# A change to a kernel

A Trainium2 kernel in Tile. Each change is traced through the code before it is run; then its result is given, and at the end why.

## The inputs

From the reference program:

~~~python
D_MODEL = 1024
BATCH = 1
SEQ = 256
DEPTH = 1
N_META = 16
DN_HEADS = 4
DN_HEAD_DIM = 128
DN_WIDTH = DN_HEADS * DN_HEAD_DIM
DN_CONV = 4
DN_CHUNK = 64
SB_HEADS = 8
SB_HEAD_DIM = 64
SB_WIDTH = SB_HEADS * SB_HEAD_DIM
SB_BLOCK = 128
N_BRANCH = 2
IN_COLS = 4 * DN_WIDTH + 2 * DN_HEADS + 3 * SB_WIDTH + N_BRANCH * D_MODEL
SPLIT_POINTS = [3 * DN_WIDTH, 4 * DN_WIDTH, 4 * DN_WIDTH + DN_HEADS, 4 * DN_WIDTH + 2 * DN_HEADS,
                4 * DN_WIDTH + 2 * DN_HEADS + 3 * SB_WIDTH]
COL_DN_V0 = 2 * DN_WIDTH
COL_SB_V0 = 4 * DN_WIDTH + 2 * DN_HEADS + 2 * SB_WIDTH
N_GROUPS = 4
EXPERTS_PER_GROUP = 8
TOP_K_IN_GROUP = 2
EXPERT_FF = 256
DEEPNORM_ALPHA = (2.0 * DEPTH) ** 0.25
DEEPNORM_BETA = (8.0 * DEPTH) ** -0.25
LN_EPS = 1e-5
RMS_EPS = 1e-6
kernel_name = "hybrid_gdn_stickbreak_hiermoe_block"
~~~

The reference program's inputs, by name, type and shape:

~~~text
x: float32 [1, 256, 1024]
meta_tokens: float32 [16, 1024]
ln_emb_g: float32 [1024]
ln_emb_b: float32 [1024]
w_in: float32 [1, 1024, 5640]
b_gate: float32 [1, 2, 1024]
dn_conv_w: float32 [1, 4, 1536]
dn_a_log: float32 [1, 4]
dn_dt_bias: float32 [1, 4]
dn_norm_g: float32 [1, 128]
w_branch_dn: float32 [1, 512, 1024]
w_branch_sb: float32 [1, 512, 1024]
w_out: float32 [1, 1024, 1024]
ln1_g: float32 [1, 1024]
ln1_b: float32 [1, 1024]
router_group_w: float32 [1, 1024, 4]
router_group_b: float32 [1, 4]
router_expert_w: float32 [1, 4, 1024, 8]
router_expert_b: float32 [1, 4, 8]
expert_w_gate: float32 [1, 4, 8, 1024, 256]
expert_w_up: float32 [1, 4, 8, 1024, 256]
expert_w_down: float32 [1, 4, 8, 256, 1024]
ln2_g: float32 [1, 1024]
ln2_b: float32 [1, 1024]
~~~

## The kernel

This version passes the check below. Parts that the changes do not touch are left out, as marked.

~~~python
from contextlib import ExitStack
import concourse.bass as bass
import concourse.tile as tile
from concourse import mybir
from concourse._compat import with_exitstack
F32 = mybir.dt.float32
F32R = mybir.dt.float32r
BF16 = mybir.dt.bfloat16
I32 = mybir.dt.int32
U32 = mybir.dt.uint32
AF = mybir.ActivationFunctionType
ALU = mybir.AluOpType
AX = mybir.AxisListType
PSUM = bass.MemoryType.PSUM
P = 128
D = 1024
KT = 8
NM = 16
NT = 256
L = NM + NT
HD = 4
HS = 8
NG = 4
EG = 8
# ... lines 25 to 30 stand in the diff
WB = 3
WR = 3
DVE_SUB = (6, 8, 10)
NW1 = 10
POOL_SUB = (1, 3)
POOL_ADD = ()
RT_AT = 2
XR_AT = (0, 6)
NW2 = 12
LN_EPS = 1e-5
RMS_EPS = 1e-6
ALPHA = 2.0 ** 0.25
NEG = -1.0e30
def f32(ap):
    return ap.bitcast(F32)
def bc(ap, shape):
    return ap.broadcast_to(shape)
def weave(fill, *chains):
    done = [0.0] * len(chains)
    live = [True] * len(chains)
    for _ in fill:
        for i, (g, n) in enumerate(chains):
            done[i] += n
            while live[i] and done[i] >= 1.0:
                done[i] -= 1.0
                live[i] = next(g, "end") != "end"
def drain(g):
    for _ in g:
        pass
@with_exitstack
def block_kernel(ctx: ExitStack, tc: tile.TileContext, io, out, dbg=None):
    nc = tc.nc
    V, A, G, T, S = nc.vector, nc.scalar, nc.gpsimd, nc.tensor, nc.sync
    ctx.enter_context(tc.manual_schedule(engines={mybir.EngineType.Pool}))
    A.preload_act_table_set("silu_and_others")
    const = ctx.enter_context(tc.tile_pool(name="const", bufs=1))
    psp_cm = tc.tile_pool(name="psp", bufs=1, space=PSUM)
    psp = psp_cm.__enter__()
    PB = {"acc": 2, "gd": 3, "sb": 3}
    def ps(tag, name):
        return psp.tile([P, 512], F32, tag=tag, bufs=PB[tag], name=name)
    def v4(t):
        return t.rearrange("p (h t) -> p h t", h=HD)
    late_cm = tc.tile_pool(name="late", bufs=1)
    lt = ctx.enter_context(late_cm)
    rg = ctx.enter_context(tc.tile_pool(name="rg", bufs=1, reuse_waits="tile"))
    br_cm = tc.tile_pool(name="br", bufs=1)
# ... lines 78 to 81 left out
    glp = ctx.enter_context(tc.tile_pool(name="glp", bufs=1, side="right", reuse_waits="tile"))
    x0_cm = tc.tile_pool(name="x0", bufs=1)
    x0 = x0_cm.__enter__()
    hx = pools["hx"].tile([P, 2048], F32, name="h1", tag="rd", bufs=1).rearrange("p (t d) -> p t d", t=2)
# ... lines 86 to 108 left out
    G.affine_select(ident, ident, pattern=[[-1, P]], compare_op=ALU.not_equal, fill=1.0, base=0, channel_multiplier=1)
    one1 = const.tile([P, 1], F32, name="one1")
    V.memset(one1, 1.0)
    half = ht.tile([P, HD], F32, name="half")
    V.memset(half, 0.5)
# ... lines 114 to 117 left out
    G.affine_select(le, le, pattern=[[1, P]], compare_op=ALU.is_ge, fill=0.0, base=0, channel_multiplier=-1)
    gt = ht.tile([P, P], F32, name="gt")
    G.memset(gt, 1.0)
    G.affine_select(gt, gt, pattern=[[-1, P]], compare_op=ALU.is_gt, fill=0.0, base=0, channel_multiplier=1)
    ones = ht.tile([P, P], F32, name="ones")
    G.memset(ones, 1.0)
    def same(t, b, n):
        t = t.rearrange("p (r j) -> p r j", j=b)
        G.affine_select(t, t, pattern=[[-b, n // b], [0, b]], compare_op=ALU.is_ge, fill=0.0, base=0, channel_multiplier=1)
        G.affine_select(t, t, pattern=[[b, n // b], [0, b]], compare_op=ALU.is_ge, fill=0.0, base=b - 1, channel_multiplier=-1)
# ... lines 128 to 158 left out
    A.copy(cols, ptr[:, :NROW])
# ... lines 160 to 166 left out
    for k in range(KT):
        pt = ps("gd" if k % 2 else "sb", f"pt{k}")
        for xa, n, c0 in ((xt[0], P, NM), (xm, NM, 0), (xt[1], P, NM + P)):
            T.transpose(pt[:, c0:c0 + n], xa[:n, k * P:(k + 1) * P], ident[:n, :n])
# ... lines 171 to 174 left out
        else:
            V.tensor_scalar(hf, pt[:, :L], gcol(k), bcol(k), op0=ALU.mult, op1=ALU.add)
            A.copy(hTh[:, k, :], hf)
        V.tensor_sub(hTl[:, k, :], hf, f32(hTh[:, k, :]))
    x0_cm.__exit__(None, None, None)
    gs_cm = tc.tile_pool(name="gs", bufs=1, reuse_waits="tile")
    mx = gs_cm.__enter__()
    wring = []
    def load_split(src, name, pool=None, bufs=WB, sub=None):
        a, b = src.shape[1:]
        wring.append(name)
        raw = lt.tile([P, 1024], F32, name=f"wr_{name}", tag=f"wr{len(wring) % WR}").rearrange("p (a b) -> p a b", a=a)
        both = (pool or rg).tile([P, 2048], F32R, name=f"ws_{name}", tag="rd", bufs=bufs)
        wh, wl = (both[:, i * 1024:(i + 1) * 1024].rearrange("p (a b) -> p a b", a=a) for i in range(2))
        S.dma_start(raw, src)
        A.copy(wh, raw)
        (sub or V).tensor_sub(wl, raw, f32(wh))
        return wh, wl
    def mm3(pt, lh, ll, rh, rl, first, last):
        T.matmul(pt, lh, rh, start=first, stop=False)
        T.matmul(pt, lh, rl, start=False, stop=False)
        T.matmul(pt, ll, rh, start=False, stop=last)
    w_in = io["w_in"].rearrange("(k p) c -> p k c", p=P)
    todo, split = [], []
    def columns(c0, n, n0, use):
        todo.extend((c0 + j * P, n0, use, j) for j in range(n // P))
# ... lines 201 to 218 left out
    idb = const.tile([P, P], BF16, name="idb")
# ... lines 220 to 224 left out
    def masks():
        G.memset(hsel, 1.0)
        G.affine_select(hsel, hsel, pattern=[[-16, HD]], compare_op=ALU.is_ge, fill=0.0, base=0, channel_multiplier=1)
        G.affine_select(hsel, hsel, pattern=[[16, HD]], compare_op=ALU.is_ge, fill=0.0, base=15, channel_multiplier=-1)
# ... lines 229 to 233 left out
        G.tensor_copy(idb, ident)
        G.tensor_scalar(negu, gt, NEG, None, op0=ALU.mult)
# ... lines 236 to 238 left out
        for b, m in off.items():
            v, o = (t.rearrange("p (r c j) -> p r c j", c=2, j=b // 2) for t in (m, ones))
            G.affine_select(v, o, pattern=[[b, P // b], [256, 2], [0, b // 2]], compare_op=ALU.is_ge, fill=0.0, base=b // 2 - 1 - 256, channel_multiplier=-1)
            if b < P:
                G.affine_select(v, v, pattern=[[-b, P // b], [0, 2], [0, b // 2]], compare_op=ALU.is_ge, fill=0.0, base=0, channel_multiplier=1)
# ... lines 244 to 246 left out
        G.affine_select(n2, n2, pattern=[[-1, P]], compare_op=ALU.not_equal, fill=1.0, base=0, channel_multiplier=1)
# ... lines 248 to 260 left out
    zT = mx.tile([P, 4, NT], F32, name="zT")
# ... lines 262 to 264 left out
    odT = [br.tile([P, HD, NT], F32R, name=f"od{n}") for n in "hl"]
    sqT = mx.tile([P, 4, NT], F32, name="sqT")
# ... lines 267 to 271 left out
    osT = [br.tile([P, 4, NT], F32R, name=f"os{n}") for n in "hl"]
# ... lines 273 to 276 left out
    def sq_use(pt, j):
        A.copy(sqT[:, j, :], pt[:, NM:L])
    def sk_use(pt, j):
        A.copy(skT[:, j, :], pt[:, :L])
    def sv_use(pt, j):
        t = mx.tile([P, L], F32, name=f"svT{j}", tag="svT", bufs=2)
        A.copy(t, pt[:, :L])
        pt2 = ps("sb", f"psv{j}")
        for i, (n, c0) in enumerate(((P, NM), (P, NM + P), (NM, 0))):
            T.transpose(pt2[:n, i * P:(i + 1) * P], t[:, c0:c0 + n], ident)
        cs = slice(j * P, (j + 1) * P)
        for i in range(2):
            A.copy(sv[i][:, cs], pt2[:, i * P:(i + 1) * P])
            A.copy(svm[i][32 * i:32 * i + NM, cs], pt2[:NM, 2 * P:3 * P])
    gate = br.tile([P, 16, NT], F32, name="gate")
# ... lines 292 to 313 left out
    baT = mx.tile([8, 64 + NT], F32, name="baT")
    A.copy(baT[:, 64:], pba[:8, NM:L])
    A.copy(baT[:, :64].rearrange("p (h t) -> p h t", h=HD), bc(pba[:8, None, :NM], [8, HD, NM]))
# ... lines 317 to 326 left out
    V.tensor_add(aa[:, :8].rearrange("p (c h) -> p c h", c=2), pb2[:, :, 4:], bc(dtb[:, None, :], [P, 2, HD]))
# ... lines 328 to 330 left out
    V.tensor_mul(jm, jm, bc(hsel[:, None, :], [64, 2, HD]))
    V.tensor_reduce(bb[:64, 8:9], jm[:, 0, :], axis=AX.X, op=ALU.add)
    V.tensor_reduce(aa[:64, 8:9], jm[:, 1, :], axis=AX.X, op=ALU.add)
# ... lines 334 to 341 left out
    def gating():
# ... lines 343 to 345 left out
        V.tensor_copy(xin[:, 2, :8].rearrange("p (c h) -> p c h", c=2), bc(alog[:, None, :], [P, 2, HD]))
# ... lines 347 to 349 left out
        V.tensor_reduce(xin[:64, 2, 8:9], je, axis=AX.X, op=ALU.add)
# ... lines 351 to 364 left out
        V.scalar_tensor_tensor(poly, poly, 1.0, zz, op0=ALU.add, op1=ALU.mult)
        V.tensor_scalar_mul(poly, poly, 2.0)
        V.scalar_tensor_tensor(poly, aa, 0.0, poly, op0=ALU.max, op1=ALU.add)
# ... lines 368 to 376 left out
    def invert(n, nh, mtf, name, box):
        bufs = 1 if n == 64 else 2
        def pst(nm):
            return ps("gd", f"{nm}{name}")[:n, :nh * n].rearrange("p (h t) -> p h t", h=nh)
        def level(b):
            mb = mx.tile([n, nh, n], F32R, name=f"mb{b}{name}", tag=f"mb{n}", bufs=2 * bufs)
            G.tensor_tensor(mb, mtf, bc(off[b][:n, None, :n], [n, nh, n]), op=ALU.mult)
# ... lines 384 to 386 left out
        V.tensor_mul(pT, mtf, bc(n2[:n, None, :n], [n, nh, n]))
# ... lines 388 to 390 left out
        A.copy(pN, p0)
# ... lines 392 to 394 left out
        while b <= top:
# ... lines 396 to 400 left out
            A.copy(xo, px)
            py = pst(f"y{b}")
            for h in range(nh):
                T.matmul(py[:, h, :], pT[:, h, :], xo[:, h, :], start=True, stop=True)
# ... lines 405 to 407 left out
            V.tensor_sub(pN, f32(pN), py)
# ... lines 409 to 416 left out
        V.tensor_sub(xo, bc(ident[:n, None, :n], [n, nh, n]), pe_)
# ... lines 418 to 427 left out
    def meta(box):
# ... lines 429 to 437 left out
        G.tensor_tensor(vsm, ssm, half[:64, :1], op=ALU.pow)
# ... lines 439 to 445 left out
        V.tensor_scalar(coef4, hsel, coefm, None, op0=ALU.mult)
# ... lines 447 to 472 left out
        A.copy(vpm, pv[:64, :P])
# ... lines 474 to 477 left out
        A.copy(St.rearrange("p h t -> p (h t)"), pS)
        box.append(St)
        yield
    def local(c, box):
        tok = slice(NM + c * P, NM + (c + 1) * P)
        Aall = mx.tile([P, HD, P], F32, name=f"Aall{c}", tag="gtmp", bufs=2)
        gc = gg[:, 4 * c:4 * c + 4]
        V.tensor_mul(Aall, bc(gt[:, None, :], [P, HD, P]), bc(gc[:, :, None], [P, HD, P]))
        pD = v4(ps("gd", f"pD{c}"))
        for h in range(HD):
            T.matmul(pD[:, h, :], Aall[:, h, :], le, start=True, stop=False)
            T.matmul(pD[:, h, :], idb, negu, start=False, stop=True)
# ... lines 490 to 492 left out
        V.tensor_mul(Es, E, bc(lt_[:, None, :], [P, HD, P]))
# ... lines 494 to 501 left out
        if c == 0:
            kd = mx.tile([P, HD, P], F32, name=f"kd{c}")
            V.tensor_mul(kd, pk, bc(esuf(c)[:, :, None], [P, HD, P]))
# ... lines 505 to 509 left out
        G.tensor_tensor(vs, ssk[:, :HD], half[:, :HD], op=ALU.pow)
# ... lines 511 to 517 left out
        V.tensor_add(mtf, mtf, bc(ident[:, None, :], [P, HD, P]))
# ... lines 519 to 529 left out
        V.tensor_scalar(rq, rq, RMS_EPS, float(P), op0=ALU.add, op1=ALU.mult)
        G.tensor_tensor(rq, rq, mhalf, op=ALU.pow)
# ... lines 532 to 536 left out
        V.tensor_mul(vsc, pv, bc(vs[:, :, None], [P, HD, P]))
# ... lines 538 to 543 left out
    def scan_state(c, st, box):
        kd, rq, s, tT, vsc, QL = box[0]
        St = st[-1]
        tok = slice(NM + c * P, NM + (c + 1) * P)
# ... lines 548 to 557 left out
        V.tensor_mul(vt, pvp, bc(s[:, :, None], [P, HD, P]))
# ... lines 559 to 584 left out
        G.tensor_tensor(sso, sso, mhalf, op=ALU.pow)
# ... lines 586 to 592 left out
        of = mx.tile([P, HD, P], F32, name=f"of{c}", tag="gtmp", bufs=2)
        V.tensor_mul(of, poT, zT[:, :, c * P:(c + 1) * P])
        A.copy(odT[0][:, :, c * P:(c + 1) * P], of)
# ... lines 596 to 600 left out
        live = [a, b]
# ... lines 602 to 614 left out
    def stick_breaking():
        for j in range(4):
            po = ps("sb", f"po{j}")
            for e in range(2):
                h = 2 * j + e
                r = slice(64 * e, 64 * e + 64)
                pz = ps("sb", f"pz{h}")
                for c, (c0, n) in enumerate(((0, N0), (N0, N1))):
                    T.matmul(pz[:, c0:c0 + n], sqT[r, j, c * P:(c + 1) * P], skT[r, j, :n], start=True, stop=False)
                    T.matmul(pz[:, c0 + n - P:c0 + n], idb, negm, start=False, stop=True)
# ... lines 625 to 628 left out
                for c0, n in ((0, N0), (N0, N1)):
                    k_ = kp[:, c0:c0 + n][:, ::-1]
                    V.tensor_tensor_scan(k_, k_, bc(one1, [P, n]), 1.0, op0=ALU.mult, op1=ALU.mult)
                    V.tensor_mul(sg[:, c0 + NM:c0 + n - 1], sg[:, c0 + NM:c0 + n - 1], kp[:, c0 + NM + 1:c0 + n])
# ... lines 633 to 637 left out
                for i, c0 in enumerate((NM, N0 + NM, N0 + NM + P)):
                    T.transpose(pw[:, i * P:(i + 1) * P], sg[:, c0:c0 + P], ident)
                T.transpose(pw[:64, 3 * P:4 * P], wm, ident)
                wT = mx.tile([P, 3, P], F32, name=f"wT{h}", tag="wT", bufs=2)
                A.copy(wT.rearrange("p a b -> p (a b)"), pw[:, :3 * P])
                wTm = mx.tile([64, P], F32, name=f"wTm{h}", tag="wTm", bufs=2)
                V.tensor_copy(wTm, pw[:64, 3 * P:4 * P])
                hc = slice(64 * h, 64 * h + 64)
                T.matmul(po[r, :P], sv[0][:, hc], wT[:, 0, :], start=True, stop=False)
                T.matmul(po[r, :P], svm[0][:, hc], wTm, start=False, stop=True)
                T.matmul(po[r, P:NT], sv[0][:, hc], wT[:, 1, :], start=True, stop=False)
                T.matmul(po[r, P:NT], sv[1][:, hc], wT[:, 2, :], start=False, stop=False)
                T.matmul(po[r, P:NT], svm[1][:, hc], wTm, start=False, stop=True)
                yield
            osf = mx.tile([P, NT], F32, name=f"osf{j}", tag="osf", bufs=2)
            A.copy(osf, po[:, :NT])
            A.copy(osT[0][:, j, :], osf)
# ... lines 655 to 657 left out
    def parameter_rows():
# ... lines 659 to 664 left out
        for i in (0, 32):
            G.affine_select(self_, self_, pattern=[[-1, 24]], compare_op=ALU.not_equal, fill=1.0, base=-i, channel_multiplier=1)
        for i, v in ((40, ALPHA), (32, 1.0), (8, ALPHA)):
            G.affine_select(asc, asc, pattern=[[0, 1]], compare_op=ALU.is_ge, fill=v, base=-i, channel_multiplier=1)
        for i, nm in enumerate(("ln1_g", "ln1_b", "ln2_g", "ln2_b", "ln_emb_g", "ln_emb_b")):
            for r in (0, 32):
                S.dma_start(lnr[r + 4 * i:r + 4 * i + 4, :], io[nm].rearrange("(n c) -> n c", n=4))
        V.tensor_scalar(lnr, lnr, asc, None, op0=ALU.mult)
        A.copy(sel, self_)
        A.copy(RB[:24], lnr[:24])
        A.copy(lnh[32:], lnr[32:])
        V.tensor_sub(RB[32:], lnr[32:], f32(lnh[32:]))
    def row(pt, i, n, start, stop):
        for q in range(2):
            c = 4 * i + 2 * n + q
            T.matmul(pt[:, q * NT:(q + 1) * NT], bc(sel[:, c:c + 1], [56, P]), RB, start=start, stop=stop)
# ... lines 681 to 687 left out
    wr = glp.tile([P, 512], F32, name="wr", tag="gl", bufs=1)[:, :KT * (NG + NE)].rearrange("p (k c) -> p k c", k=KT)
    S.dma_start(wr[:, :, :NG], io["router_group_w"].rearrange("(k p) c -> p k c", p=P))
    for g in range(NG):
        S.dma_start(wr[:, :, NG + g * EG:NG + (g + 1) * EG], io["router_expert_w"][g].rearrange("(k p) e -> p k e", p=P))
# ... lines 692 to 698 left out
    raw = {}
# ... lines 700 to 702 left out
    taken = {"gu": 0, "rd": 0}
    def unit(tag, name):
        order = gu_order if tag == "gu" else dn_order
        k = order[taken[tag] % len(order)]
        taken[tag] += 1
        return pools[k].tile([P, 4096 if tag == "gu" else 2048], F32, name=name, tag=tag, bufs=order.count(k))
    def load_gu(*es):
        for e in es:
            if e < NE:
                raw[e] = [unit("gu", f"gu{e}").rearrange("p (a k f) -> p a k f", a=2, k=KT), None]
                for a_, nm in enumerate(("expert_w_gate", "expert_w_up")):
                    S.dma_start(raw[e][0][:, a_], io[nm][e].rearrange("(p k) f -> p k f", k=KT))
    def load_dn(*es):
        for e in es:
            if e < NE:
                raw[e][1] = unit("rd", f"dn{e}").rearrange("p (r d) -> p r d", r=2)
                S.dma_start(raw[e][1], io["expert_w_down"][e].rearrange("(p r) d -> p r d", r=2))
# ... lines 720 to 722 left out
    mgT = [tl.tile([P, KT, NT], F32R, name=f"mg{n}") for n in "hl"]
# ... lines 724 to 743 left out
    def router():
# ... lines 745 to 751 left out
        A.copy(ln1c, plc[:, :2 * KT])
        for i, (o, c) in enumerate(((wrb, KT), (wr, 0))):
            G.tensor_tensor(o, wr, bc(ln1c[:, c:c + KT][:, :, None], [P, KT, NG + NE]), op=ALU.mult)
            V.tensor_reduce(wrk[:, i, :], o.rearrange("p k c -> p c k"), axis=AX.X, op=ALU.add)
        pws = ps("gd", "pws")[:, :2 * (NG + NE)].rearrange("p (i c) -> p i c", i=2)
        T.matmul(pws, bc(one1, [P, P]), wrk, start=True, stop=True)
        V.tensor_add(bias, bias, pws[:, 0, :])
        V.tensor_copy(wsum, pws[:, 1, :])
    def residual(n):
        for i, op in ((4, ALU.mult), (5, ALU.add)):
            pt = ps("gd", f"pem{i}{n}")
            row(pt, i, n, True, True)
            gb = tl.tile([P, 512], F32, name=f"gb{i}{n}", tag="gbr", bufs=2)
            A.copy(gb, pt)
# ... lines 766 to 768 left out
    for f in range(0, KT, 2):
        ws = [(weights(f), odT), (weights(f + 1), osT)]
        for j in range(2):
            cs = slice(j * P, (j + 1) * P)
            pts = []
            for b, ((wh, wl), o_) in enumerate(ws):
                pt = ps("acc" if b else "sb", f"pbr{f + j}_{b}")
                for k in range(4):
                    mm3(pt[:, :NT], wh[:, k, cs], wl[:, k, cs], o_[0][:, k, :], o_[1][:, k, :], k == 0, k == 3)
                pts.append(pt)
            t0 = tl.tile([P, NT], F32, name=f"m0{f + j}", tag="m0", bufs=2)
            t1 = tl.tile([P, NT], F32, name=f"m1{f + j}", tag="m1", bufs=2)
            V.tensor_mul(t0, pts[0][:, :NT], gate[:, f + j, :])
            V.tensor_mul(t1, pts[1][:, :NT], gate[:, 8 + f + j, :])
            (G if f + j in POOL_ADD else V).tensor_tensor(t0, t0, t1, op=ALU.add)
            A.copy(mgT[0][:, f + j, :], t0)
# ... lines 785 to 790 left out
    xn_cm = tc.tile_pool(name="xn", bufs=1, reuse_waits="tile")
    xn = ctx.enter_context(xn_cm)
# ... lines 793 to 796 left out
    hv = [h1[t].rearrange("p (q k) -> p k q", k=KT) for t in range(2)]
    st1 = [keep.tile([P, 2, 6], F32, name=f"st1{i}") for i in range(2)]
    xnh, xnl = [], []
    spill = nc.dram_tensor("spill", (NT, D), F32).ap()
    def logits_half(t, n):
        pt = ps("sb", f"h1T{t}{n}")
# ... lines 803 to 805 left out
        for i, cp in enumerate((V.tensor_copy, A.copy)):
            cp(h1T[:, 2 * i:2 * i + 2, :], pt[:, i * NT:(i + 1) * NT].rearrange("p (k t) -> p k t", k=2))
        plg = plgs[t]
        for k in range(4):
            T.matmul(plg, h1T[:, k, :], wr[:, 4 * n + k, :], start=n + k == 0, stop=n == 1 and k == 3)
    def scale_residual(t):
        G.tensor_tensor(h1[t], h1[t], g1s, op=ALU.mult)
    def logits(t, pool):
# ... lines 814 to 823 left out
        A.activation(h1[t], h1[t], AF.Identity, bias=nmr, scale=r)
        for l_, n in ((xnh, "h"), (xnl, "l")):
            l_.append(pool.tile([P, 1024], F32R, name=f"xn{n}{t}", tag=f"xn{t}{n}").rearrange("p (k q) -> p k q", k=KT))
        A.dma_start(spill[t * P:(t + 1) * P, :], h1[t])
        A.copy(xnh[t], hv[t])
        G.tensor_sub(xnl[t], hv[t], f32(xnh[t]))
    desc = keep.tile([P, EG], F32, name="desc")
    G.iota(desc, [[-1, EG]], base=EG, channel_multiplier=0, allow_small_or_imprecise_dtypes=True)
# ... lines 832 to 834 left out
    def route(t):
        def s_(name, n=NG * EG):
            return keep.tile([P, n], F32, name=f"{name}{t}", tag=f"r{name}", bufs=1)
        gl, el = lg[:, t, :NG], lg[:, t, NG:].rearrange("p (g e) -> p g e", g=NG)
        v3 = lambda x: x.rearrange("p (g e) -> p g e", g=NG)
        d3 = bc(desc[:, None, :], [P, NG, EG])
        x3 = lambda m: bc(m[:, :, None], [P, NG, EG])
        V.tensor_reduce(gm[:, t, :], gl, axis=AX.X, op=ALU.max)
        a, b, og = s_("ga", NG), s_("gb", 1), s_("go", NG)
        V.scalar_tensor_tensor(a, gl, gm[:, t, :], desc[:, :NG], op0=ALU.is_equal, op1=ALU.mult)
        V.tensor_reduce(b, a, axis=AX.X, op=ALU.max)
        V.tensor_scalar(og, a, b, None, op0=ALU.is_equal)
        x, ms = el, []
        for i in range(2):
            m, a, b, o = s_(f"m{i}", NG), s_("a"), s_("b", NG), s_("o")
            V.tensor_reduce(m, x, axis=AX.X, op=ALU.max)
            V.tensor_tensor(v3(a), x, x3(m), op=ALU.is_equal)
            V.tensor_tensor(v3(a), v3(a), d3, op=ALU.mult)
            V.tensor_reduce(b, v3(a), axis=AX.X, op=ALU.max)
            V.tensor_tensor(v3(o), v3(a), x3(b), op=ALU.is_equal)
# ... lines 855 to 862 left out
        V.tensor_reduce(dm[:, t, :], ms[0], axis=AX.X, op=ALU.add)
    plgs = [ps("gd", f"plg{t}")[:, :NG + NE] for t in range(2)]
    for n in range(2):
        pts = [ps("acc", f"pw{n}_{t}") for t in range(2)]
        ns = slice(n * 512, (n + 1) * 512)
        if n:
            ws = [weights(12)] + [load_split(*stream[13 + i], wo, 3, G if 13 + i in POOL_SUB else V) for i in range(3)]
            load_gu(0, 1, 2, 3)
            load_dn(0, 1, 2)
            g1s = f32(lt.tile([P, 1024], F32R, name="g1s", tag="wr0"))
            for i in range(2):
                pt = ps("sb", f"pg1s{i}")
                row(pt, 0, i, True, True)
                A.copy(g1s[:, i * 512:(i + 1) * 512], pt)
        steps = [(t, i) for t in range(2) for i in range(4)] if n else [(t, i) for i in range(4) for t in range(2)]
        for t, i in steps:
            wh, wl = ws[i] if n else weights(8 + i)
            ts_ = slice(t * P, (t + 1) * P)
            for k in range(2):
                kk = 2 * i + k
                mm3(pts[t], mgT[0][:, kk, ts_], mgT[1][:, kk, ts_], wh[:, k, :], wl[:, k, :], kk == 0, kk == KT - 1)
            if i == 3:
                V.scalar_tensor_tensor(h1[t][:, ns], h1[t][:, ns], ALPHA, pts[t], op0=ALU.mult, op1=ALU.add)
                V.bn_stats(st1[t][:, n, :], h1[t][:, ns])
                if n == 0:
                    logits_half(t, 0)
                elif t == 0:
                    logits(t, xn)
    wo_cm.__exit__(None, None, None)
    mo = ctx.enter_context(tc.tile_pool(name="mo", bufs=1, reuse_waits="tile"))
    rt_cm = tc.tile_pool(name="rt", bufs=1, reuse_waits="tile")
    rt = rt_cm.__enter__()
    oneb = rt.tile([P, P], BF16, name="oneb")
    G.memset(oneb, 1.0)
    offs = rt.tile([P, 1 + NE], F32, name="offs")
    G.memset(offs[:, 0:1], 1.0)
    iot = rt.tile([P, NSLOT], F32, name="iot")
    G.iota(iot, [[1, NSLOT]], base=1, channel_multiplier=0, allow_small_or_imprecise_dtypes=True)
    logits(1, xn)
    tl_cm.__exit__(None, None, None)
    psp_cm.__exit__(None, None, None)
    pools["ee"] = ctx.enter_context(tc.tile_pool(name="ee", bufs=1, side="right", reuse_waits="tile"))
    load_dn(3)
    load_gu(4, 5)
    load_dn(4, 5)
    psm = ctx.enter_context(tc.tile_pool(name="psm", bufs=1, space=PSUM, reuse_waits="tile"))
# ... lines 909 to 917 stand in the diff
        for _ in range(n):
            T.matmul(pwm[:src.shape[1], :P], src, ident, start=True, stop=True)
    warm_up(lg.rearrange("p t c -> p (t c)"), NW1, "pwm1")
    def r2(name, n=1):
        return rt.tile([P, 2, n], F32, name=name)
    pr = pm("y", "pr")
    T.matmul(pr[:, :NE], ltb, asb[:, 0, :], start=True, stop=True)
    T.matmul(pr[:, NE:2 * NE], oneb, asb[:, 0, :], start=True, stop=False)
    T.matmul(pr[:, NE:2 * NE], ltb, asb[:, 1, :], start=False, stop=True)
    T.matmul(pr[:, 2 * NE:3 * NE], oneb, asb[:, 0, :], start=True, stop=False)
    T.matmul(pr[:, 2 * NE:3 * NE], oneb, asb[:, 1, :], start=False, stop=True)
    rkc = rt.tile([P, 3, NE], F32, name="rkc")
    V.tensor_scalar_min(rkc[:, 2, :], pr[:, 2 * NE:3 * NE], float(CAP))
    V.tensor_copy(rkc[:, :2, :].rearrange("p a e -> p (a e)"), pr[:, :2 * NE])
    warm_up(rkc.rearrange("p a e -> p (a e)"), NW2, "pwm2")
    rk = rkc[:, :2, :]
    cnt = rt.tile([1, NE], F32, name="cnt")
    A.copy(cnt, pr[:1, 2 * NE:3 * NE])
    V.tensor_tensor_scan(offs[:, 1:], bc(one1, [P, NE]), rkc[:, 2, :], 1.0, op0=ALU.mult, op1=ALU.add)
    pos = rt.tile([P, 2, NE], F32, name="pos")
    V.tensor_add(pos, rk, bc(offs[:, None, :NE], [P, 2, NE]))
    V.scalar_tensor_tensor(pos, rk, float(CAP), pos, op0=ALU.is_lt, op1=ALU.mult)
    q2, psel = rt.tile([P, 2, 2, NE], F32, name="q2"), rt.tile([P, 2, 2], F32, name="psel")
    V.tensor_mul(q2, AA, bc(pos[:, None, :, :], [P, 2, 2, NE]))
    V.tensor_reduce(psel, q2, axis=AX.X, op=ALU.add)
    xp = ctx.enter_context(tc.tile_pool(name="xp", bufs=1, side="right", reuse_waits="tile"))
    XS = xp.tile([P, KT, NSLOT + CAP], F32, name="XS")
    XA = f32(lt.tile([P, 1024], F32R, name="XA", tag="wr2").rearrange("p (k s) -> p k s", k=KT))
    S2 = lt.tile([P, 1024], F32R, name="S2", tag="wr1").rearrange("p (t s) -> p t s", t=2)
    S1 = [S2[:, t, :] for t in range(2)]
    px = {}
    def gather(c, k, tag):
        pt = px[c, k] = pm(tag, f"px{c}{k}").rearrange("p (k s) -> p k s", k=2)
        for i in range(2):
            for t in range(2):
                s_ = S1[t][:, c * NT:(c + 1) * NT]
                T.matmul(pt[:, i, :], xnh[t][:, k + i, :], s_, start=t == 0, stop=False)
                T.matmul(pt[:, i, :], xnl[t][:, k + i, :], s_, start=False, stop=t == 1)
    def affine(dst, src, k, eng):
        if eng is A:
            A.activation(dst, src, AF.Identity, bias=b1[:, k:k + 1], scale=g1[:, k:k + 1])
        else:
            eng.tensor_scalar(dst, src, g1[:, k:k + 1], b1[:, k:k + 1], op0=ALU.mult, op1=ALU.add)
    for c in range(2):
        cs_ = slice(c * NT, (c + 1) * NT)
        for t in range(2):
            s_ = S1[t][:, cs_]
            V.tensor_scalar(s_, iot[:, cs_], psel[:, 0, t:t + 1], None, op0=ALU.is_equal)
            V.scalar_tensor_tensor(s_, iot[:, cs_], psel[:, 1, t:t + 1], f32(s_), op0=ALU.is_equal, op1=ALU.add)
        for k in range(0, KT, 2):
            gather(c, k, ("g", "g", "t", "y")[k // 2] if c else f"y{k // 4}{k // 2 % 2}")
            if c == 0:
                for i in range(2):
                    affine(XA[:, k + i, :], px[c, k][:, i, :2 * CAP], k + i, A if i else V)
# ... lines 972 to 994 stand in the diff
    V.scalar_tensor_tensor(t0, rk, 1.0, asb, op0=ALU.add, op1=ALU.mult)
    V.tensor_scalar_add(mrk, t0, -1.0)
    rkT = mo.tile([NE, NT], BF16, name="rkT")
    ge, gp = r2("ge", NG), r2("gp")
    V.tensor_sub(ge, gl, bc(gm, [P, 2, NG]))
    A.activation(ge, ge, AF.Sigmoid, scale=-1.0)
    V.reciprocal(ge, ge)
    V.tensor_scalar_add(ge, ge, -1.0)
    V.tensor_reduce(gp, ge, axis=AX.X, op=ALU.add)
    V.reciprocal(gp, gp)
    CW = []
    for i in range(2):
        w_ = r2(f"w{i}")
        A.activation(w_, dm, AF.Sigmoid, scale=(1.0, -1.0)[i])
        V.tensor_mul(w_, w_, gp)
        c = mo.tile([P, 2, NE], F32, name=f"cw{i}")
        V.tensor_mul(c, AA[:, i], bc(w_, [P, 2, NE]))
        CW.append(c)
    A.activation(rt.tile([P, 2, 1], F32, name="warmed"), dm, AF.Silu)
# ... lines 1014 to 1027 stand in the diff
    hd = []
    occ = mo.tile([P, 1], F32, name="occ")
# ... lines 1030 to 1051 stand in the diff
        prk = pm("t", "prk")
# ... lines 1053 to 1087 stand in the diff
    def overflow(t, hT, ow):
        S.dma_start(ow[:, :1024], spill[t * P:(t + 1) * P, :])
        for k4 in range(2):
            pt = pm("g", f"opt{t}{k4}")
            for k in range(4):
                T.transpose(pt[:, k * P:(k + 1) * P], ow[:, :1024].rearrange("p (q k) -> p k q", k=KT)[:, 4 * k4 + k, :], ident)
            for k in range(4):
                affine(hT[:, 4 * k4 + k, :], pt[:, k * P:(k + 1) * P], 4 * k4 + k, V)
        with tc.For_i(0, NE, 1) as e:
            one = bass.ds(e, 1)
            V.tensor_copy(occ, cov[:, t, one])
            og = pm("g", f"og{t}")
            for k2 in range(0, KT, 2):
                ogu = ow[:, :1024].rearrange("p (i k f) -> p i k f", k=2, i=2)
                for i, nm in enumerate(("expert_w_gate", "expert_w_up")):
                    S.dma_start(ogu[:, i], io[nm][one].rearrange("o (p k) f -> p (o k) f", k=KT)[:, k2:k2 + 2, :])
                for k in range(2):
                    T.matmul(og, hT[:, k2 + k, :], ogu[:, :, k, :], start=k2 + k == 0, stop=k2 + k == KT - 1)
            oo = f32(xn.tile([P, 1024], F32R, name=f"oh{t}", tag="xn0h"))[:, :512]
            oh = oo[:, :FF]
            A.activation(oh, og[:, :FF], AF.Silu)
            V.scalar_tensor_tensor(oh, og[:, FF:], occ, oh, op0=ALU.mult, op1=ALU.mult)
            pt = pm("t", f"ot{t}")
            for r in range(2):
                T.transpose(pt[:, r * P:(r + 1) * P], oh.rearrange("p (q r) -> p r q", r=2)[:, r, :], ident)
            oT = oo[:, FF:].rearrange("p (a b) -> p a b", a=2)
            A.copy(oT.rearrange("p a b -> p (a b)"), pt[:, :NT])
            for n in range(2):
                cs_ = slice(n * 512, (n + 1) * 512)
                odn = ow[:, 1024:].rearrange("p (r d) -> p r d", r=2)
                S.dma_start(odn, io["expert_w_down"][one].rearrange("o (p r) d -> p (o r) d", r=2)[:, :, cs_])
                for r in range(2):
                    T.matmul(y[t][n], oT[:, r, :], odn[:, r, :], start=False, stop=False)
    G.memset(XS[:, :, NSLOT:], 0.0)
# ... lines 1122 to 1171 stand in the diff
        for t in range(2):
            V.bn_stats(st2[t][:, n, :], y[t][n])
    mv2, nm2, rs2, nr2 = (const.tile([P, 2, w], F32, name=f"{n}2") for n, w in (("mv", 2), ("nm", 1), ("rs", 1), ("nr", 1)))
    for t in range(2):
        V.bn_aggr(mv2[:, t, :], st2[t])
    G.tensor_scalar(rs2, mv2[:, :, 1:2], LN_EPS, None, op0=ALU.add)
    G.tensor_tensor(rs2, rs2, mhalf[:, :2, None], op=ALU.pow)
    V.tensor_scalar_mul(nm2, mv2[:, :, 0:1], -1.0)
    norm = [(nm2[:, t, :], rs2[:, t, :], nr2[:, t, :]) for t in range(2)]
    hx = unit("rd", "o").rearrange("p (t d) -> p t d", t=2)
    def quarter(t, n):
        return hx[:, t, :][:, n * 512:(n + 1) * 512], slice(n * 512, (n + 1) * 512), t, n
    o, ns, t, n = quarter(1, 1)
    nmu, r, nmr = norm[1]
    V.tensor_mul(nmr, nmu, r)
    A.activation(o, y[t][n], AF.Identity, bias=nmr, scale=r)
    G.tensor_tensor(o, o, g2[:, ns], op=ALU.mult)
    G.tensor_tensor(o, o, b2[:, ns], op=ALU.add)
    A.dma_start(out[P:, ns], o)
    for o, ns, t, n in (quarter(0, 0), quarter(0, 1), quarter(1, 0)):
        V.scalar_tensor_tensor(o, y[t][n], norm[t][0], g2[:, ns], op0=ALU.add, op1=ALU.mult)
        V.scalar_tensor_tensor(o, o, norm[t][1], b2[:, ns], op0=ALU.mult, op1=ALU.add)
        S.dma_start(out[t * P:(t + 1) * P, ns], o)
_SHAPES = {
    "x": (NT, D), "meta_tokens": (NM, D), "ln_emb_g": (D,), "ln_emb_b": (D,), "w_in": (D, 5640), "b_gate": (2, D),
    "dn_conv_w": (4, 1536), "dn_a_log": (HD,), "dn_dt_bias": (HD,), "dn_norm_g": (P,), "w_branch_dn": (512, D),
    "w_branch_sb": (512, D), "w_out": (D, D), "ln1_g": (D,), "ln1_b": (D,), "router_group_w": (D, NG),
    "router_group_b": (NG,), "router_expert_w": (NG, D, EG), "router_expert_b": (NE,),
    "expert_w_gate": (NE, D, FF), "expert_w_up": (NE, D, FF), "expert_w_down": (NE, FF, D), "ln2_g": (D,), "ln2_b": (D,),
}
def kernel(**inputs):
    import numpy as np
    import concourse.bacc as bacc
    from concourse.bass_utils import run_bass_kernel_spmd
    nc = bacc.Bacc("TRN2", target_bir_lowering=False, num_devices=1, dynamic_dma_scratch_size=1024)
    arrays, io = {}, {}
    for name, shape in _SHAPES.items():
        a = np.ascontiguousarray(np.asarray(inputs[name]).reshape(shape))
        arrays[name] = a
        io[name] = nc.dram_tensor(name, shape, mybir.dt.from_np(a.dtype), kind="ExternalInput").ap()
    out = nc.dram_tensor("out", (NT, D), F32, kind="ExternalOutput").ap()
    with tile.TileContext(nc) as tc:
        block_kernel(tc, io, out)
    r = run_bass_kernel_spmd(nc, [arrays], core_ids=[0])
    return r.results[0]["out"].reshape(1, NT, D)
~~~

## The check

Each version is built for the chip and then run in the instruction-level simulator with its race detector on. The run must end, and the outputs must be finite and agree with the reference within bounds. A version can fail by a data race, a semaphore race, a deadlock, NaN or inf, wrong values, a read of memory that it has not written, or a refusal by the build. The simulator fills memory that was never written with NaN and refuses most reads of bytes that still belong to an earlier tile. Tile gives a tile its slot at its first write; tiles of one tag take their slots in the order in which the code first writes them, while other ready work may be reordered; a deadlock over slots is found when the kernel is built. The race detector takes semaphore waits and drains, with what follows from them, as order. Queue order serves between TensorE's matmuls and transposes, except in the row-tile case below; on another engine it does not order a compute instruction's write after an earlier compute instruction's read, whatever the distance. It also counts as data races, when nothing orders them, two engines on one PSUM bank and 32-partition quadrant, reads included; two matmuls from different row tiles of one tiling mode into one bank and quadrant; and two Pool instructions in which different Q7 cores both read or both write the same 16 partitions, the cores being counted from each operand's start partition. A wait on an engine's compute instruction covers its earlier compute instructions. Most reads of SBUF or PSUM bytes last written under another tensor's name are refused, padding included.

## Change 1, to the kernel above

~~~diff
--- before.py
+++ after.py
@@ -25,6 +25,7 @@
 NE = NG * EG
 FF = 256
 CAP = 64
+QC = 32
 NSLOT = 2 * NT
 GU_EX, DN_EX = 4, 3
 GU_EE, GU_MP = 2, 1
@@ -909,9 +910,10 @@
     def pm(tag, name):
         return psm.tile([P, 512], F32, tag=tag, bufs=2 if tag == "g" else 1, name=name)
     scale_residual(1)
-    smod = mo.tile([P, 1], F32, name="smod")
-    G.iota(smod[:CAP], [[0, 1]], base=0, channel_multiplier=1, allow_small_or_imprecise_dtypes=True)
-    G.iota(smod[CAP:], [[0, 1]], base=0, channel_multiplier=1, allow_small_or_imprecise_dtypes=True)
+    smod = mo.tile([P, 3], F32, name="smod")
+    for w, c, b in ((CAP, 0, 0), (QC, 1, 0), (QC, 2, QC)):
+        for i in range(0, P, w):
+            G.iota(smod[i:i + w, c:c + 1], [[0, 1]], base=b, channel_multiplier=1, allow_small_or_imprecise_dtypes=True)
     gl = lg[:, :, :NG]
     def warm_up(src, n, name):
         pwm = pm("g", name)
@@ -972,23 +974,27 @@
     offi = mo.tile([1, NE], I32, name="offi")
     V.tensor_scalar_add(offi, offs[:1, :NE], -1.0)
     xsd = {}
-    def slots(e, eng):
-        j, h = e // 2, e % 2
-        if h == 0:
-            xsd[j] = f32(lt.tile([P, 1024], F32R, name=f"xs{j}", tag=f"wr{j % 2}").rearrange("p (k s) -> p k s", k=KT))
+    def slots(u, i, eng, part=0):
+        es, w = units[u]
+        e = es[i]
+        if i == 0:
+            xsd[u, part] = f32(lt.tile([P, 1024], F32R, name=f"xs{u}{part}", tag=f"wr{(u + part) % 2}").rearrange("p (k s) -> p k s", k=KT))
         et = mybir.EngineType.Activation if eng is A else mybir.EngineType.DVE
         off_ = nc.values_load(offi[0:1, e:e + 1], engines=(et,), min_val=0, max_val=CAP if e < 2 else NSLOT) if e else 0
-        win = (XA if e < 2 else XS)[:, :, bass.ds(off_, CAP)] if e else XA[:, :, :CAP]
-        dst = xsd[j][:, :, CAP * h:CAP * h + CAP]
-        (A.copy if eng is A else V.tensor_copy)(dst, win)
-    slots(0, A)
-    slots(1, V)
+        win = (XA if e < 2 else XS)[:, :, bass.ds(off_ + part * w, w)] if e else XA[:, :, :w]
+        (A.copy if eng is A else V.tensor_copy)(xsd[u, part][:, :, w * i:w * i + w], win)
+    units = [((2 * j, 2 * j + 1), CAP) for j in range(2)] + [(tuple(range(q, q + 4)), QC) for q in range(4, NE - 4, 4)]
+    NQ = len(units) - 2
+    units += [((2 * j, 2 * j + 1), CAP) for j in range(NE // 2 - 2, NE // 2)]
+    slots(0, 0, A)
+    slots(0, 1, V)
     for c in (1, 0):
         for k in range(KT):
             affine(XS[:, k, c * NT:(c + 1) * NT], px[c, k - k % 2][:, k % 2, :], k, A if k % 2 else V)
-    cmax = rt.tile([1, 1], F32, name="cmax")
-    V.tensor_reduce(cmax, cnt, axis=AX.X, op=ALU.max)
-    cmi = mo.tile([1, 1], I32, name="cmi")
+    cmax = rt.tile([1, EG], F32, name="cmax")
+    V.tensor_reduce(cmax, cnt.rearrange("p (q c) -> p q c", c=4), axis=AX.X, op=ALU.max)
+    V.tensor_reduce(cmax[:, :1], cmax, axis=AX.X, op=ALU.max)
+    cmi = mo.tile([1, EG], I32, name="cmi")
     V.tensor_copy(cmi, cmax)
     mrk = mo.tile([P, 2, NE], BF16, name="mrk")
     t0 = rt.tile([P, 2, NE], F32, name="mrk0")
@@ -1014,14 +1020,14 @@
     cov = mo.tile([P, 2, NE], F32, name="cov")
     V.tensor_add(cov, CW[0], CW[1])
     V.scalar_tensor_tensor(cov, rk, float(CAP), cov, op0=ALU.is_ge, op1=ALU.mult)
-    rhs = glp.tile([P, 512], F32, name="rh", tag="gl", bufs=1).rearrange("p (i s) -> p i s", i=4)
+    rhs = glp.tile([P, 512], F32, name="rh", tag="gl", bufs=1)[:, :4 * CAP].rearrange("p (i s) -> p i s", i=4)
     for i in range(2):
         q, a = rt.tile([P, 2, NE], F32, name=f"qr{i}"), r2(f"rs{i}")
         V.scalar_tensor_tensor(q, rk, 1.0, AA[:, i], op0=ALU.add, op1=ALU.mult)
         V.tensor_reduce(a, q, axis=AX.X, op=ALU.add)
         for t in range(2):
-            V.tensor_scalar(rhs[:, 2 * i + t, :].rearrange("p (a s) -> p a s", a=2), bc(iot[:, None, :CAP], [P, 2, CAP]), a[:, t, :], None, op0=ALU.is_equal)
-    cs = mo.tile([P, NE // 2], F32, name="cs")
+            V.tensor_scalar(rhs[:, 2 * i + t, :], iot[:, :CAP], a[:, t, :], None, op0=ALU.is_equal)
+    cs = mo.tile([P, 2 * NQ + 4], F32, name="cs")
     rt_cm.__exit__(None, None, None)
     mp = pools["mp"] = ctx.enter_context(tc.tile_pool(name="mp", bufs=1, reuse_waits="tile"))
     load_gu(6)
@@ -1030,22 +1036,24 @@
     two = lambda t: [t[:, i * NT:(i + 1) * NT] for i in range(2)]
     sct = two(lt.tile([P, 1024], F32R, name="sc", tag="wr2"))
     gst = two(f32(xn.tile([P, 1024], F32R, name="gs", tag="xn1l")))
-    half = lambda h: slice(CAP * h, CAP * h + CAP)
     pgd, pyd, ptd = {}, {}, {}
-    def gate_up(j, ks):
-        if 0 in ks:
-            pgd[j] = pm("g", f"pg{j}")
-        for k in ks:
-            for h in range(2):
-                T.matmul(pgd[j][half(h), :], xsd[j][:, k, half(h)], raw[2 * j + h][0][:, :, k, :], start=k == 0, stop=k == KT - 1)
+    def cols_of(u):
+        es, w = units[u]
+        return [(e, slice(w * i, w * i + w)) for i, e in enumerate(es)]
+    def gate_up(u, part=0):
+        pgd[u, part] = pm("g", f"pg{u}{part}")
+        for k in range(KT):
+            for e, c in cols_of(u):
+                T.matmul(pgd[u, part][c, :], xsd[u, part][:, k, c], raw[e][0][:, :, k, :], start=k == 0, stop=k == KT - 1)
     def weigh():
         pt = pm("y", "pcs")
-        for i in range(2):
-            for t in range(2):
-                T.matmul(pt[:, :NE], rhs[:, 2 * i + t, :], CW[i][:, t, :], start=t + i == 0, stop=t + i == 2)
-        pc2 = pt[:, :NE].rearrange("p (j h) -> p h j", h=2)
-        V.tensor_copy(cs[:CAP], pc2[:CAP, 0, :])
-        V.tensor_copy(cs[CAP:], pc2[CAP:, 1, :])
+        for o, n_, e0, c0, w in ((0, NQ, 4, 0, QC), (NQ, NQ, 4, QC, QC), (2 * NQ, 2, 0, 0, CAP), (2 * NQ + 2, 2, NE - 4, 0, CAP)):
+            n = P // w
+            for i in range(2):
+                for t in range(2):
+                    for c in range(n):
+                        T.matmul(pt[w * c:w * c + w, o:o + n_], rhs[:, 2 * i + t, c0:c0 + w], CW[i][:, t, e0 + c:e0 + c + n * n_ - n + 1:n], start=t + i == 0, stop=t + i == 2)
+        V.tensor_copy(cs, pt[:, :2 * NQ + 4])
         both = glp.tile([P, 512], F32, name="hd", tag="gl", bufs=1).rearrange("p (i r s) -> p i r s", i=2, r=2)
         hd.extend(both[:, i] for i in range(2))
     def ranks():
@@ -1053,35 +1061,39 @@
         for t in range(2):
             T.matmul(prk[:NE, t * P:(t + 1) * P], mrk[:, t, :], idb, start=True, stop=True)
         A.copy(rkT, prk[:NE, :NT])
-    def scatter_map(j):
-        ptd[j] = pm("t", f"pt{j}")
-        for h in range(2):
-            T.matmul(ptd[j][half(h), NT:], bc(idb[:NE, 2 * j + h:2 * j + h + 1], [NE, CAP]), rkT, start=True, stop=True)
-        V.tensor_scalar(sct[j % 2], ptd[j][:, NT:], smod, None, op0=ALU.is_equal)
-    def activate(j):
-        pg, gs = pgd.pop(j), gst[j % 2]
+    def scatter_map(u, part=0):
+        pt = ptd[u, part] = pm("t", f"pt{u}{part}")
+        for e, c in cols_of(u):
+            T.matmul(pt[c, NT:], bc(idb[:NE, e:e + 1], [NE, units[u][1]]), rkT, start=True, stop=True)
+        i = 0 if units[u][1] == CAP else 1 + part
+        V.tensor_scalar(sct[(u + part) % 2], pt[:, NT:], smod[:, i:i + 1], None, op0=ALU.is_equal)
+    def activate(u, part=0):
+        pg, gs = pgd.pop((u, part)), gst[(u + part) % 2]
+        i = u - 2 + part * NQ if units[u][1] == QC else 2 * NQ + (u if u < 2 else u - NQ)
         A.activation(gs, pg[:, :FF], AF.Silu)
-        V.scalar_tensor_tensor(gs, pg[:, FF:], cs[:, j:j + 1], gs, op0=ALU.mult, op1=ALU.mult)
-    def turn(j):
-        hv = gst[j % 2].rearrange("p (q r) -> p r q", r=2)
-        pt = ptd.pop(j)
+        V.scalar_tensor_tensor(gs, pg[:, FF:], cs[:, i:i + 1], gs, op0=ALU.mult, op1=ALU.mult)
+    def turn(u, part=0):
+        hv = gst[(u + part) % 2].rearrange("p (q r) -> p r q", r=2)
+        pt = ptd.pop((u, part))
         for r in range(2):
             T.transpose(pt[:, r * P:(r + 1) * P], hv[:, r, :], ident)
-        A.copy(hd[j % 2], pt[:, :NT].rearrange("p (r s) -> p r s", r=2))
-    def down(j, n, tag):
-        py = pm(tag, f"py{j}{n}")
+        A.copy(hd[(u + part) % 2], pt[:, :NT].rearrange("p (r s) -> p r s", r=2))
+    yyn = [0]
+    def down(u, n, tag, part=0):
+        py = pm(tag, f"py{u}{n}{part}")
         for r in range(2):
-            for h in range(2):
-                T.matmul(py[half(h), :], hd[j % 2][:, r, half(h)], raw[2 * j + h][1][:, r, n * 512:(n + 1) * 512], start=r == 0, stop=r == 1)
-        yy = xn.tile([P, 1024], F32R, name=f"yy{j}{n}", tag=("xn0h", "xn0l", "xn1h")[(2 * j + n) % 3]).rearrange("p (a b) -> p a b", a=2)
+            for e, c in cols_of(u):
+                T.matmul(py[c, :], hd[(u + part) % 2][:, r, c], raw[e][1][:, r, n * 512:(n + 1) * 512], start=r == 0, stop=r == 1)
+        yy = xn.tile([P, 1024], F32R, name=f"yy{u}{n}{part}", tag=("xn0h", "xn0l", "xn1h")[yyn[0] % 3]).rearrange("p (a b) -> p a b", a=2)
+        yyn[0] += 1
         A.copy(yy[:, 0, :], py)
         V.tensor_sub(yy[:, 1, :], py, f32(yy[:, 0, :]))
-        pyd[j, n] = yy
-    def scatter(j, n):
-        yy = pyd.pop((j, n))
-        for p_ in range(2):
-            for t in range(2):
-                T.matmul(y[t][n], sct[j % 2][:, t * P:(t + 1) * P], yy[:, p_, :], start=False, stop=p_ == 1 and j == NE // 2 - 1)
+        pyd[u, n, part] = yy
+    def scatter(u, n, part=0, ts=(0, 1)):
+        yy = pyd[u, n, part]
+        for t in ts:
+            for p_ in range(2):
+                T.matmul(y[t][n], sct[(u + part) % 2][:, t * P:(t + 1) * P], yy[:, p_, :], start=False, stop=p_ == 1 and u == len(units) - 1)
     def residual_add(n, t):
         T.matmul(y[t][n], ident, h1[t][:, n * 512:(n + 1) * 512], start=True, stop=False)
         row(y[t][n], 1, n, False, False)
@@ -1122,50 +1134,108 @@
     y = [[pm(f"y{t}{n}", f"y{t}{n}") for n in range(2)] for t in range(2)]
     ms = tc.manual_schedule(engines={mybir.EngineType.PE, mybir.EngineType.Activation, mybir.EngineType.DVE})
     ms.__enter__()
-    NJ = NE // 2
-    for t in range(2):
+    NU = len(units)
+    three = (mybir.EngineType.PE, mybir.EngineType.Activation, mybir.EngineType.DVE)
+    def next_slots(u):
+        if u < NU:
+            for i in range(len(units[u][0])):
+                slots(u, i, V if i % 2 else A)
+    def pairs(a, first):
+        b = a + 1
+        gate_up(a)
+        next_slots(b)
+        if first:
+            load_gu(7, 8)
+            for t in range(2):
+                for n in range(2):
+                    residual_add(n, t)
+            load_dn(6)
+            weigh()
+            ranks()
+        scatter_map(a)
+        activate(a)
+        gate_up(b)
+        if first:
+            load_gu(9, 10)
+        turn(a)
+        next_slots(b + 1)
+        scatter_map(b)
+        activate(b)
+        if first:
+            down(a, 0, "y")
+        turn(b)
+        if not first:
+            overflow_all()
+            second_rows()
+            down(a, 0, "y")
+        down(a, 1, "g")
+        if first:
+            load_dn(7, 8)
+        scatter(a, 0)
+        down(b, 0, "y")
+        scatter(a, 1)
+        down(b, 1, "g")
+        if first:
+            load_dn(9, 10)
+            for n in range(2):
+                scatter(b, n)
+        else:
+            for t in range(2):
+                for n in range(2):
+                    scatter(b, n, ts=(t,))
+    def four(u):
+        e0 = units[u][0][0]
+        gate_up(u)
+        scatter_map(u)
+        activate(u)
+        most = nc.values_load(cmi[0:1, e0 // 4:e0 // 4 + 1], engines=three, min_val=0, max_val=NT)
+        turn(u)
+        with tc.If(most > QC):
+            for i in range(4):
+                slots(u, i, V if i % 2 else A, 1)
+            gate_up(u, 1)
+            scatter_map(u, 1)
+            activate(u, 1)
+            turn(u, 1)
+        last = e0 + 8 == NE
+        if last:
+            load_gu(NE - 1)
+            load_dn(*range(NE - 5, NE - 1))
+        else:
+            load_gu(*range(e0 + 7, e0 + 11))
+        next_slots(u + 1)
         for n in range(2):
-            residual_add(n, t)
-    weigh()
-    ranks()
-    for j in range(NJ + 1):
-        if j < NJ:
-            gate_up(j, range(2))
-        if j > 1:
-            scatter(j - 2, 1)
-        if j < NJ:
-            scatter_map(j)
-            gate_up(j, range(2, 4))
-        if j > 0:
-            down(j - 1, 0, "y")
-        if j + 1 < NJ:
-            slots(2 * j + 2, A)
-            slots(2 * j + 3, V)
-        if j < NJ:
-            gate_up(j, range(4, KT))
-            if j == 0:
-                load_dn(6)
-            load_gu(2 * j + 7, 2 * j + 8)
-            activate(j)
-        if j > 0:
-            scatter(j - 1, 0)
-            down(j - 1, 1, "y" if j < NJ else "g")
-            load_dn(2 * j + 5, 2 * j + 6)
-        if j < NJ:
-            turn(j)
-        if j == NJ - 1:
-            most = nc.values_load(cmi[0:1, 0:1], min_val=0, max_val=NT)
-            with tc.If(most > CAP):
-                ow = unit("rd", "ow")
-                hT = f32(lt.tile([P, 1024], F32R, name="hT", tag="wr0").rearrange("p (k s) -> p k s", k=KT))
-                for t_ in range(2):
-                    overflow(t_, hT, ow)
-    scatter(NJ - 1, 1)
-    g2, b2 = (f32(lt.tile([P, 1024], F32R, name=f"{n}2s", tag=t)) for n, t in (("g", "wr0"), ("b", "wr1")))
-    for i, n, tag in ((2, 0, "g"), (3, 0, "g"), (2, 1, "y"), (3, 1, "t")):
-        pt = pm(tag, f"ln2{i}{n}")
-        row(pt, i, n, True, True)
-        A.copy((g2, b2)[i - 2][:, n * 512:(n + 1) * 512], pt)
+            down(u, n, "yg"[n])
+        for n in range(2):
+            scatter(u, n)
+        with tc.If(most > QC):
+            for n in range(2):
+                down(u, n, "yg"[n], 1)
+            for n in range(2):
+                scatter(u, n, 1)
+        if last:
+            load_dn(NE - 1)
+        elif e0 + 12 < NE:
+            load_dn(*range(e0 + 7, e0 + 11))
+    def overflow_all():
+        most = nc.values_load(cmi[0:1, 0:1], min_val=0, max_val=NT)
+        with tc.If(most > CAP):
+            ow = unit("rd", "ow")
+            hT = f32(lt.tile([P, 1024], F32R, name="hT", tag="wr0").rearrange("p (k s) -> p k s", k=KT))
+            for t_ in range(2):
+                overflow(t_, hT, ow)
+    g2b2 = []
+    def second_rows():
+        g2b2.extend(f32(lt.tile([P, 1024], F32R, name=f"{n}2s", tag=t)) for n, t in (("g", "wr0"), ("b", "wr1")))
+        for i, n, tag in ((2, 0, "g"), (3, 0, "y"), (2, 1, "g"), (3, 1, "y")):
+            pt = pm(tag, f"ln2{i}{n}")
+            row(pt, i, n, True, True)
+            A.copy(g2b2[i - 2][:, n * 512:(n + 1) * 512], pt)
+    pairs(0, True)
+    for u in range(2, NU - 2):
+        four(u)
+    pairs(NU - 2, False)
+    g2, b2 = g2b2
     ms.__exit__(None, None, None)
     st2 = [const.tile([P, 2, 6], F32, name=f"st2{t}", tag="st", bufs=3) for t in range(2)]
     for n in range(2):
~~~

### Trace

1. Hunks in diff order.
 - `QC = 32` is new.
 - `smod` grows to [P,3], filled by ten Pool iotas.
 - `slots` takes unit, index and part; `units` lists pairs and fours; `cmax` and `cmi` become [1,8].
 - `rhs` shrinks to 4×64 columns of tag `gl`; `cs` is [P,16].
 - `gate_up`, `scatter_map`, `activate`, `turn`, `down` and `scatter` are indexed by (u, part), and `weigh` loops over tuples, with 32- or 64-row PSUM slices of tags `g`, `t`, `y`.
 - The main loop becomes `pairs`, `four`, `overflow_all` and `second_rows`, with two `tc.If(most > QC)` per four.

2. Unit arithmetic. `range(4, 28, 4)` gives six fours, so NQ = 6 and NU = 10: units 0 and 1 hold experts 0 to 3, units 2 to 7 hold 4 to 27, units 8 and 9 hold 28 to 31. `four` sees e0 = 4, 8, ..., 24, and `cmi[e0//4]` is index 1 to 6. Index 0 is overwritten by the total maximum, and group 0 is never asked for by `four`. The reduce into `cmax[:, :1]` reads eight elements and emits its one result after them, so overlapping its input is harmless.

3. `smod` on Pool. Columns: (64, c0, base 0), (32, c1, base 0), (32, c2, base 32). Partition p of column 2 holds 32 + p mod 32, since the iota counts from its slice's start. Does the Q7 rule bite? `smod[0:64, 0:1]` puts partitions 32–47 on core 2, and `smod[32:64, 1:2]` puts them on core 0, with no printed wait between. Both write partitions 32–47, in different 4-byte words. No byte is written twice or read by Pool, so there is no value hazard. Whether the detector compares partitions alone or actual bytes is not settled by the code. On the bare-partition reading, the full-height `scale_residual(1)` followed directly by `smod[CAP:]` (cores 4–7, then 0–3, on 64–127) would already count, and that version passes. The byte reading therefore fits better. This stays a residual risk for B.

4. `weigh` by hand. First tuple: n = 4, slice `4+c : 25+c : 4` gives six experts 4+c, ..., 24+c into rows 32c, columns 0–5. Second tuple: the same experts with `rhs` columns 32–63, into columns 6–11. Third: n = 2, slice `c : c+3 : 2` gives experts c and c+2, into 12–13. Fourth: 28+c and 30+c, into 14–15, end bound 32. Every row of all 16 columns is written before `V.tensor_copy(cs, pt[:, :16])`. Could start flags damage sums? The PSUM page of the Trainium skill says first_mm clears bits over a bank and its quadrants, not data. Within a tuple the c values own different quadrants, and each tuple finishes before the next starts, so nothing open is cleared. `activate` picks u−2+6·part, 12+u, or 12+u−6 = 14, 15, which matches.

5. Windows. `XS` has 512+64 columns. The furthest part-1 window is 512+32+32 = 576, exactly the end. `XA` has 128 columns, and expert 1 reaches 64+64. The tail is zeroed by `G.memset(XS[:, :, NSLOT:], 0.0)`. Rows past an expert's count get weight zero in `cs` and finite inputs.

6. PSUM matmuls. `gate_up` for a four writes rows 0, 32, 64, 96 with K = 128: column tiles, one row tile. `scatter_map` uses K = 32 from partition 0, again one row tile. Each quadrant gets its own `start` at k = 0, so interleaved groups do not clear one another. Operands are SBUF, outputs one bank of 512 columns. Legal start partitions.

7. Weight rings. The old cadence (`load_gu(2j+7, ...)` after pair j) implies seven slots in each ring. Unit 0 frees gu 0,1 before 7,8; unit 1 frees 2,3 before 9,10. At e0 = 4, gu 11–14 take slots of 4–7 after the first If, the last reader. At e0 = 20, 27–30 take 20–23; at 24, `load_gu(31)` takes 24.
 Down ring: 7,8 follow `down(0, ...)`, 9,10 follow `down(1, ...)`, and 11–14 follow the second If. At e0 = 16, 23–26 are loaded; at 20 nothing is loaded. At 24, 27–30 replace 20–23, whose reads ended in the previous unit, before `down` needs 27. Then 31 replaces 24 after its If. `ow` takes 25's slot and `o` takes 26's, both finished. No cycle appears.

8. Parity buffers. Part 1 of unit u uses `gst`, `sct`, `hd` at (u+1)%2 and tag `wr{(u+1)%2}`. Does it overwrite something pending? Unit u−1 has scattered fully before u's first If. Next, `next_slots(u + 1)` reuses the same wr tag after `gate_up(u, 1)`, its last reader. `scatter(u, n)` still reads `sct[u%2]`, untouched. Unit u+1 writes `sct[(u+1)%2]` only after the second If.

9. Output tiles. `yyn` cycles three tags. In `pairs` the fourth `down` reuses the tag of (a,0), and `scatter(a, 0)` stands earlier on TensorE. In `four`, at most two are live and both scatter before the If takes more. Tag `t`: `turn` ends one map before the next `scatter_map`, and `prk` is copied first. Tag `g`: `down(a, 1, "g")` needs the bank of `pgd[a]`, already activated.

10. The last pair. `overflow_all` comes after `turn(b)`, so `t`, both `g` banks and wr0 are reusable; `oh` on xn0h follows the fours' scatters. `second_rows` then takes wr0 and wr1 after both gate_ups. `stop` lands at unit 9, after the overflow accumulation with `stop=False`.

11. The Ifs. `most` is loaded on `three` engines, and the bodies print only TensorE, Scalar and Vector work; Sync loads stand outside. Could a load overtake a conditional reader? The reads are recorded accesses that Tile makes the reuse wait for. How the builder balances semaphores for engines outside the branch is not printed. Register lifetimes across two branches are likewise unseen.

12. Space and names. The tiles in `mo` and `rt` ask for only tens of bytes more before padding, and `rh` only loses columns of the same tile. `hd` is first written by `turn` after `weigh` has read `rhs`. `units` exists before the first `slots` call.

13. Forecast. Indices, rings, flags and parities agree. The riskiest new access is the part-1 reuse of `sct`/`hd` across branches, closed by the full scatter of unit u−1 before unit u. The remaining doubts are the 32-row Pool iotas over partitions other cores wrote, and three-engine branches. A pass is the likelier result, with B ahead of D otherwise.

Verdict before the run: it passes the check (chance of passing: 68 in 100).

### Result

The version passed the check. It also gave the right result on a Trainium2 chip.

## Why change 1 passed

A near version deadlocked:

~~~text
DeadlockException: Deadlock detected!
Tile ot0_5819 (needed by I-5764, BassTileConditionalBlock from kernel.py::1220) is waiting for a slot of tag 't' of pool 'psm' (bufs=1); all of that tag's slots are held by pt90_5744.
If the tiles on a line above must be live at the same time, raise bufs= for their tag or give some of them another tag.
  line 1281, in kernel: with tile.TileContext(nc) as tc:
~~~

From that version to this one:

~~~diff
--- before.py
+++ after.py
@@ -1162,9 +1162,11 @@
         scatter_map(b)
         activate(b)
+        if first:
+            down(a, 0, "y")
+        turn(b)
         if not first:
             overflow_all()
             second_rows()
-        down(a, 0, "y")
-        turn(b)
+            down(a, 0, "y")
         down(a, 1, "g")
         if first:
~~~

Tag `t` of pool `psm` has one slot, because `pm` gives `bufs=2` only to `g`. In `pairs(8, False)`, `scatter_map(b)` puts unit 9's `pt90` there, and its last reader is the `A.copy` in `turn(b)`. `overflow` also writes tiles of that tag (`ot0`, then `ot1`) inside `tc.If(most > CAP)`. The block is scheduled as a unit, and PE, Activation and DVE follow written order under `manual_schedule`. The slot must therefore be free before the branch begins.

The line that keeps this right is `turn(b)`, placed ahead of `overflow_all()`.

The near version called `overflow_all()` first and `turn(b)` after it. Its message shows the effect: `ot0_5819`, needed by the conditional block `I-5764`, waits for tag `t` of `psm` (bufs=1), held by `pt90_5744`. The only code that ends `pt90` stood behind the waiting block.

The rule comes from the message, with `pm` in the code fixing the single buffer. In the passing order `down(a, 0, "y")` follows the block when `first` is false, and precedes `turn(b)` when it is true. The diff moves it too, but the message names only tag `t`.

The trace in hindsight. Step 10 decided it: "`overflow_all` comes after `turn(b)`, so `t`, both `g` banks and wr0 are reusable". Step 9 had already counted tag `t` one map at a time.

Step 3 is false in "`scale_residual(1)` followed directly by `smod[CAP:]`": in the old code the `smod[:CAP]` iota stands between them. Its "byte reading" was a guess. The check as stated counts same-partition writes by different cores, and the pass does not show whether a wait orders the iotas or bytes are compared.

Step 11 describes only the `most > QC` branches. The `If` in `overflow_all` loads `most` without `engines=`, and its body issues `S.dma_start`, so "Sync loads stand outside" is false there. Its doubt about branches on three engines is settled for this build and run. Step 7 inferred seven slots per ring while the order lists are left out.

To carry over. When a conditional block under a manual schedule allocates from a one-buffer PSUM tag, check that the last reader of that tag's current tile is written before the block.
